# A change to a kernel

A Trainium2 kernel in raw Bass. Each change is traced through the code before it is run; then its result is given, and at the end why.

## The inputs

From the reference program:

~~~python
D_MODEL = 1024
BATCH = 1
SEQ = 512
DEPTH = 1
CHUNK = 64
GROUP_W = 512
N_GROUPS = 3
D_MIX = N_GROUPS * GROUP_W
H_A = 4
DH_A = GROUP_W // H_A
CONV_K = 4
POOL_WINDOWS = (2, 4, 8, 16)
N_POOL = len(POOL_WINDOWS)
DC_B = GROUP_W // N_POOL
H_C = 4
DH_C = GROUP_W // H_C
N_MEM = 256
EPS = 1e-6
_SIZES = (2 * GROUP_W, GROUP_W, GROUP_W, GROUP_W, 2 * H_A, GROUP_W, GROUP_W, GROUP_W, GROUP_W)
N_IN = sum(_SIZES)
_OFFS = tuple(int(v) for v in np.cumsum(_SIZES)[:-1])
SG_CHUNK = 128
SG_WIDTH = D_MODEL
SG_GROUPS = 8
SG_GROUP_DIM = SG_WIDTH // SG_GROUPS
GLA_HEADS = 4
GLA_KEY_DIM = D_MODEL // 2
GLA_VAL_DIM = D_MODEL
GLA_HEAD_K = GLA_KEY_DIM // GLA_HEADS
GLA_HEAD_V = GLA_VAL_DIM // GLA_HEADS
GLA_GATE_RANK = 16
GLA_GATE_TEMP = 16.0
GLA_CHUNK = 64
D_FF = 4 * D_MODEL
LN_EPS = 1e-5
DEEPNORM_ALPHA = (2.0 * DEPTH) ** 0.25
DEEPNORM_BETA = (8.0 * DEPTH) ** -0.25
D_IN = sum(SPLITS)
SPLIT_POINTS = [int(s) for s in np.cumsum(SPLITS)[:-1]]
def setup_inputs(seed=0):
    out = dict(first_inputs(seed))
    for name, value in second_inputs(seed + 1).items():
        if name != "x":
            out[name + "_2"] = value
    return out
def setup_inputs(seed=0):
    import zlib
    import numpy as np
    out = dict(_drawn_inputs(seed))
    spreads = {}
    factors = {'conv_b': 8.0,
     'mem_norm_g': 8.0,
     'b_in_2': 6.169,
     'sg_ln_g_2': 53.465,
     'sg_ln_b_2': 200.0,
     'sg_b_s_2': 6.223,
     'gla_w_gate2_2': 3.219,
     'gla_b_gate_2': 7.963,
     'gla_norm_g_2': 6.806,
     'ln1_b_2': 2.818,
     'ln2_b_2': 2.738,
     'pool_scale': 2.736,
     'mlstm_norm_g': 2.744}
    for name, (base, spread) in spreads.items():
        noise = np.random.default_rng([zlib.crc32(name.encode()), seed]).standard_normal(out[name].shape)
        drawn = base * np.exp(spread * noise) if base else spread * noise
        out[name] = __import__('jax').numpy.asarray(drawn.astype(out[name].dtype))
    for name, factor in factors.items():
        out[name] = (out[name] * factor).astype(out[name].dtype)
    return out
~~~

## The kernel

This version passes the check below. Parts that the changes do not touch are left out, as marked.

~~~python
import numpy as np
P = 128
S = 512
D = 1024
TT = S // P
KC = D // P
NMEM = 256
MT = NMEM // P
H = 4
GW = 512
RMS_EPS = 1e-6
LN_EPS = 1e-5
SCALE = float(P) ** -0.5
ALPHA = 2.0 ** 0.25
LEVELS = 7
WINDOWS = (2, 4, 8, 16)
K1 = 1024
DV = 256
PAD = 8
ML_OFF = (0, 512, 896, 1152)
def block_list(a):
    w_in, w_kv, w_out = a["w_in"][0], a["w_mem_kv"][0], a["w_out"][0]
    w_in2, w_out2, w_ff1, w_ff2 = a["w_in_2"][0], a["w_out_2"][0], a["w_ff1_2"][0], a["w_ff2_2"][0]
    def chunks(w):
        return w.rearrange("(k p) n -> p k n", p=P)
    blocks = []
    def fm(name, w, c0, width):
        for c in range(c0, c0 + width, 256):
            blocks.append(("fm", name, chunks(w)[:, :, c:c + 256]))
    def tm(name, w, c0, width, groups):
        for c in range(c0, c0 + width, 512):
            for g in groups:
# ... lines 33 to 38 stand in the diff
    tm("o", w_in, 3 * GW, GW, (0, 1))
    z_a = 4 * GW
    u = 5 * GW + 2 * H
    fm("qc", w_in, u + 2 * GW, GW)
    fm("z_a", w_in, z_a, GW)
    fm("z_c", w_in, u + 3 * GW, GW)
    fm("u", w_in, u, GW)
    fm("z_b", w_in, u + GW, GW)
    tm("w_out", w_out, 0, D, (0, 2, 1))
    low = 5 * D
    fm("q2", w_in2, 2 * D, 256)
    blocks.append(("fm", "low", chunks(w_in2)[:, :, low:low + P]))
# ... lines 51 to 62 left out
def two_blocks(nc, a, out, x1_spill):
# ... lines 64 to 71 left out
    blocks = block_list(a)
# ... lines 73 to 76 left out
    first = {name: of[0] for name, of in steps.items()}
# ... lines 78 to 81 left out
    def at(name, shape, offset, dt=f32):
        return nc.alloc_sbuf_tensor_at(name, shape, dt, offset=offset)
    def place(name, shape, dt=f32, size=4):
        n = int(np.prod(shape[1:])) * size
        t = at(name, shape, top[0], dt)
        top[0] += (n + 31) // 32 * 32
        return t
    RAW = [place(f"w_raw{i}", [P, 2048]) for i in range(2)]
    WH = [place(f"w_hi{i}", [P, 2048], f32r) for i in range(2)]
    WL = [place(f"w_lo{i}", [P, 2048], f32r) for i in range(2)]
    XS = top[0]
    top[0] += 32 * K1
    TH = place("act_t_hi", [P, KC, S], f32r)
    TL = place("act_t_lo", [P, KC, S], f32r)
    A = top[0]
    top[0] += 88 * K1 + 64
    IDENT = place("ident", [P, P])
    TRIU = place("triu", [P, P])
# ... lines 100 to 110 stand in the diff
    RST = place("rstd", [P, 16])
    RTMP = place("rstd_tmp", [P, 16])
    G8 = place("gates", [P, TT, 2 * H])
    LF = place("log_f", [P, TT, H])
# ... lines 115 to 120 left out
    SSUM = place("row_sum", [P, H])
    BN = place("bn", [P, TT, 2, 6])
    MV = place("mean_var", [P, TT, 2])
    ETOT = place("exp_total", [P, H * TT])
# ... lines 125 to 134 stand in the diff
    PP = [at(f"mlstm_p{i}", [P, 1280], XS + 8 * K1 + 5 * K1 * i) for i in range(2)]
    HM = [at(f"mlstm_h{i}", [P, TT, P], XS + 18 * K1 + 2 * K1 * i) for i in range(2)]
    SQ = at("mlstm_sq", [P, TT, P], XS + 22 * K1)
    QC = at("q_c", [P, H, S], XS + 24 * K1)
# ... lines 139 to 148 left out
    Y = at("y", [P, 12, S], A + 16 * K1)
# ... lines 150 to 158 left out
    UP = at("u_padded", [P, 4, PAD + S], A + 40 * K1)
# ... lines 160 to 163 left out
    WSR = at("w_s_rows", [P, 8, P], A)
# ... lines 165 to 169 left out
    R = at("r_silu", [P, KC, S], A + 56 * K1)
# ... lines 171 to 179 left out
    L1G = at("ln1_g_all", [P, D], A + 72 * K1)
    L1B = at("ln1_b_all", [P, D], A + 76 * K1)
    L2G = at("ln2_g_all", [P, D], A + 80 * K1)
# ... lines 183 to 189 stand in the diff
    with ctx:
        bank = [ctx.enter_context(nc.psum_tensor(f"bank{b}", [P, 512], f32)) for b in range(8)]
        def sem(name):
            return ctx.enter_context(nc.semaphore(name))
        w_loaded = [sem(f"w_loaded{i}") for i in range(2)]
        w_hi, w_lo, w_used = sem("w_hi_done"), sem("w_lo_done"), sem("w_block_used")
# ... lines 196 to 203 stand in the diff
                                                                ("poolw", "bv", "ws", "sg", "bs", "ln1", "ln2"))
# ... lines 205 to 211 stand in the diff
        ml_arg, ml_exp, ml_ss, ml_h = sem("mlstm_arg"), sem("mlstm_exp"), sem("mlstm_ss"), sem("mlstm_h_done")
        max_done, probs_done = sem("softmax_max"), sem("probs_normed")
        pooled, yb_done, x1_done = sem("pooled"), sem("yb_done"), sem("x1_done")
        lg_min, lg_softplus = sem("logit_min"), sem("logit_softplus")
        lv_arg, lv_exp, lv_qk = sem("level_arg"), sem("level_exp"), sem("level_operands")
        av_gelu, vhat_done, vh_ready, ga_sig, gb_sig = (sem(s) for s in
                                                        ("av_gelu", "vhat_done", "vh_ready", "ga_sigmoid", "gb_sigmoid"))
        qc_exp, qcum_done, kd_arg, kd_exp, kd_done, etot_done = (sem("gla_" + s) for s in
                                                                ("qcum_exp", "qcum", "kdec_arg", "kdec_exp", "kdec", "exp_total"))
        m_ready = sem("m_ready")
        centered = sem("ln_centered")
        ln_var, h1_done, h2_done, f1_done = sem("ln_var"), sem("h1_done"), sem("h2_done"), sem("f1_done")
        pool_chain, dve_chain, act_chain = sem("pool_chain"), sem("dve_chain"), sem("act_chain")
        block = ctx.enter_context(nc.Block())
        turn, uses, block_done = {}, [0] * 8, {}
        def full(eng, key):
            b, u = turn[key]
            eng.wait_ge(bank_full[b], u + 1)
            return bank[b]
        def free(ins, key):
            ins.then_inc(bank_free[turn[key][0]], 1)
        def drained(eng, key):
            b, u = turn[key]
# ... lines 235 to 248 stand in the diff
        LV = first["v2"]
        GO = LV + 2 * LEVELS + 4
        SG = first["a_u"] + 4
        PAIRED = (WO + 5, WO2 + 3)
        E_WO2 = 6
        E_FF2 = E_WO2 + 4
# ... lines 255 to 257 left out
        def _(pe):
# ... lines 259 to 267 left out
            def three(dst, lh, ll, rh, rl, start, stop):
                pe.matmul(dst, lh, rh, start=start, stop=False)
                pe.matmul(dst, lh, rl, start=False, stop=False)
                return pe.matmul(dst, ll, rh, start=False, stop=stop)
            def fm_block(n, xh, xl, tokens=S, chunk_ready=None):
                wh, wlo = weights(n, (WH, WL))
                pe.wait_ge(w_lo, n + 1)
                for t in range(wh.shape[2] // P):
                    key = ("fm", n, t)
                    dst = take(t, key)[:, 0:tokens]
                    for k in range(KC):
                        if chunk_ready and t == 0:
                            chunk_ready(k)
                        last = three(dst, wh[:, k, tile_of(t)], wlo[:, k, tile_of(t)], xh[:, k, :], xl[:, k, :],
                                     k == 0, k == KC - 1)
                    give(last, key)
                b, u = turn[key]
                block_done[n] = (bank_full[b], u + 1)
# ... lines 286 to 306 left out
            def tm_block(n, g, groups, lhs, tiles=TT):
                wh, wlo = weights(n, (WH, WL))
                pe.wait_ge(w_lo, n + 1)
# ... lines 310 to 322 left out
                else:
                    n_used[0] += 1
                    last.then_inc(w_used, 1)
# ... lines 326 to 332 stand in the diff
                    if j == 0:
                        pe.wait_ge(w_lo, n + b)
                        pe.wait_ge(x_lo, e + b + 1)
# ... lines 336 to 351 left out
            def staged(slot):
                h, l = quarters(XH[slot][:, :]), quarters(XL[slot][:, :])
                return lambda kk: (h[:, kk, :], l[:, kk, :])
            def resident(h, l, g):
                return lambda kk: (h[:, 4 * g + kk, :], l[:, 4 * g + kk, :])
            def turn_four(src, b, key):
                dst = take(b, key)
                for i in range(4):
                    last = pe.transpose(dst[:, tile_of(i)], src(i), IDENT[:, :])
                give(last, key)
            def turn_mem():
                pe.wait_ge(ident_in, 16)
                pe.wait_ge(mem_normed, MT)
                for c in range(KC):
# ... lines 366 to 368 left out
                    for j in range(MT):
                        q = (c % 2) * NMEM + j * P
# ... lines 371 to 389 stand in the diff
                pe.wait_ge(ones_set, 1)
                pe.wait_ge(tables_in, 16 * 4)
                dst = take(6, "F")
                for j in range(TT):
                    for i in range(j + 1):
                        last = pe.matmul(dst[:, H * j:H * j + H], (TRIU if i == j else ONES)[:, :], LF[:, i, :],
                                         start=i == 0, stop=i == j)
                give(last, "F")
            def g_rows():
                pe.wait_ge(g_done, 1)
                dst = take(7, "g_rows")
                for j in range(TT):
                    last = pe.transpose(dst[0:H, tile_of(j)], GG[:, j, :], IDENT[:, :])
                give(last, "g_rows")
            def m_all(h, b):
                pe.wait_ge(m_done, 1)
                dst = take(b, ("m_all", h))
                give(pe.matmul(dst[:, :], NSEL[:, h, :], MROW[:, :], start=True, stop=True), ("m_all", h))
            def m_columns():
                dst = take(7, "m_columns")
                for j in range(TT):
                    last = pe.transpose(dst[:, H * j:H * j + H], MROW[:, tile_of(j)], IDENT[0:H, 0:H])
                give(last, "m_columns")
            def mlstm_scores(h):
                pe.wait_ge(qk_done, 8)
                for i, b, c0 in ((0, 2, 0), (1, 3, 0), (3, 3, 384), (2, 4, 0)):
                    key = ("ms", h, b)
                    if i != 3:
                        take(b, key)
                    last = pe.matmul(bank[b][:, c0:c0 + S - i * P], QK[:, 4 + h, tile_of(i)], QK[:, h, i * P:S],
                                     start=True, stop=True)
                    if i != 1:
                        give(last, key)
            def mlstm_sums(h):
                for b in (2, 3, 4):
                    drained(pe, ("ms", h, b))
                if h == 0:
                    for j in range(TT):
                        drained(pe, ("tm", first["v"], j))
                pe.wait_ge(ones_set, 2)
                for j in range(TT):
                    key, c = ("num", h, j // 2), j % 2 * (P + 1)
                    if j % 2 == 0:
                        dst = take(5 + j // 2, key)
                    for i in range(j + 1):
                        w = ML_OFF[i] + (j - i) * P
                        last = pe.matmul(dst[:, c:c + P + 1], PP[h % 2][:, w:w + P], V[:, i, h, :], start=i == 0, stop=i == j)
                    if j % 2:
                        give(last, key)
            def mlstm_turn(h):
                pe.wait_ge(ml_h, h + 1)
                turn_four(lambda j: HM[h % 2][:, j, :], 7, ("hT", h))
# ... lines 442 to 511 left out
            def gla_out(j):
                if j == 0:
                    for h in range(H):
                        drained(pe, ("lv", LEVELS - 1, h // 2))
                        drained(pe, ("kdT", h))
                        for half in range(2):
                            drained(pe, ("tm", first["v2"] + 2 * half, h))
# ... lines 519 to 538 left out
            def gla_turn(j):
                for i in range(2):
                    drained(pe, ("o2", j, i))
                for i in range(2):
                    turn_four(lambda c: OJ[:, tile_of(4 * i + c)], 6 + i, ("oT", j, i))
# ... lines 544 to 550 stand in the diff
                    drained(pe, ("wsT", 0))
                    drained(pe, ("wsT", 1))
# ... lines 553 to 557 left out
            def turn_row(name, done, j):
                pe.wait_ge(done, j + 1)
# ... lines 560 to 577 stand in the diff
                if n == WO - 1: pool_mix()
# ... lines 579 to 587 left out
            for n in range(ff1_0):
# ... lines 589 to 598 left out
                elif name == "km":
                    fm_block(n, MEMH, MEML, NMEM, (lambda k: drained(pe, ("memT", k // 2))) if i == 0 else None)
                elif name == "vm":
                    tm_block(n, i, 2, resident(MEMH, MEML, i), MT)
                elif name in ("w_out", "w_out2"):
                    g = len(WO_GROUPS) if name == "w_out" else 2
                    pe.wait_ge(x_lo, i + 1 + (0 if name == "w_out" else E_WO2))
                    tm_block(n, i % g, g, staged(i % 2))
# ... lines 607 to 613 stand in the diff
            with pe.Fori(0, 7) as i:
                for b in range(2):
                    n = ff1_0 + 2 + b
                    wh, wlo = weights(n, (WH, WL))
                    pe.wait_ge(w_lo, i * 2 + (n + 1))
# ... lines 619 to 630 left out
            for half in range(2):
                n0, e0, used0 = ff2_0 + 8 * half, E_FF2 + 8 * half, n_used[0]
                def group(g, more=0):
                    wh, wlo = weights(n0 + g, (WH, WL))
                    lhs = staged(g % 2)
                    pe.wait_ge(w_lo, more + (n0 + g + 1))
                    pe.wait_ge(x_lo, more + (e0 + g + 1))
# ... lines 638 to 666 left out
        def _(act):
# ... lines 668 to 671 left out
                act.wait_ge(act_chain, links[0])
# ... lines 673 to 682 stand in the diff
                act.dma_start(IDENT[:, :], a["c_ident"]).then_inc(ident_in, 16)
                act.dma_start(VC[:, :], a["vector_columns"]).then_inc(columns_in, 16)
            def mean_squares(dst, src, c, before=0):
                if before:
                    act.wait_ge(squared, before)
                act.activation(dst, src, ACT.Square, scale=1 / 32, accum_out=SSQ[:, c:c + 1]).then_inc(squared, 1)
            def gates_softplus():
                drained(act, "gates")
                link(act.activation(GT1[:, :, :], G8[:, :, H:2 * H], ACT.Abs))
                link(act.activation(GT1[:, :, :], GT1[:, :, :], ACT.Exp, scale=-1.0))
                act.activation(GT1[:, :, :], GT1[:, :, :], ACT.Ln, bias=1.0).then_inc(softplus_done, 1)
            def copy_m(h):
                b = full(act, ("m_all", h))
                free(act.activation(MB[:, h, :], b[:, :], ACT.Copy), ("m_all", h))
            def den_floor():
                drained(act, "m_columns")
                act.activation(FLOOR[:, :, :], FLOOR[:, :, :], ACT.Exp, scale=-1.0).then_inc(floor_done, 1)
# ... lines 700 to 739 left out
            def rows_hi(name, j):
                for i in range(2):
                    b = full(act, (name, j, i))
                    act.activation(TH[:, 4 * i:4 * i + 4, tile_of(j)], quarters(b[:, :]), ACT.Copy).then_inc(t_hi, 1)
            def side(n):
                if n == 0:
# ... lines 746 to 761 stand in the diff
                if n == LG: logits_softplus()
# ... lines 763 to 777 left out
            def drain(n):
                name, i = name_of(n)
                fm = [(("fm", n, t), 2 * i + t) for t in range(2)]
# ... lines 781 to 784 left out
                if name in ("vm", "v", "o") and i == 1:
                    dst, f = {"vm": (VM, ACT.Copy), "v": (V, ACT.Copy), "o": (O, ACT.Sigmoid)}[name]
                    for j in range(MT if name == "vm" else TT):
                        b = full(act, ("tm", n - 1, j))
                        to, src = (dst[:, j, :, 0:P], quarters(b[:, :])) if name == "v" else (dst[:, j, :], b[:, :])
                        free(act.activation(to, src, f), ("tm", n - 1, j))
                if name in ("q", "k"):
                    c0 = 4 if name == "k" else 0
                    for key, c in fm:
                        b = full(act, key)
                        act.activation(QK[:, c0 + c, :], b[:, :], ACT.Identity, bias=col(C_CB + c0 + c),
                                       scale=col(C_CW + 24 + c0 + c)).then_inc(conv_first, 1)
                    for key, c in fm:
                        drained(act, key)
                        act.activation(QK[:, c0 + c, :], QK[:, c0 + c, :], ACT.Silu).then_inc(qk_done, 1)
# ... lines 800 to 805 left out
                if name == "w_out" and i == 5:
                    def squares(j):
                        drained(act, ("tm", n - 2, j))
                        mean_squares(SINK[:, :], RES[:, j, :], 6 + j, MT + TT + j)
# ... lines 810 to 816 stand in the diff
                    rows_hi("x1T", 2)
# ... lines 818 to 823 left out
                if name in ("a_u", "g_a", "r", "g_b"):
                    for key, c in fm:
# ... lines 826 to 828 left out
                        if name == "g_a":
                            act.activation(b[:, :], b[:, :], ACT.Sigmoid, bias=col(C_B2G + c)).then_inc(ga_sig, 1)
                        if name == "r":
                            if c == 0:
                                full(act, ("sg", 7))
                            free(act.activation(R[:, c, :], b[:, :], ACT.Silu, bias=col(C_B2 + 32 + c)), key)
                        if name == "g_b":
                            act.activation(b[:, :], b[:, :], ACT.Sigmoid, bias=col(C_B2G + 8 + c)).then_inc(gb_sig, 1)
# ... lines 837 to 844 stand in the diff
                name, i = name_of(n + 1)
                if name == "w_out":
                    if i == 0: drained(act, ("hT", H - 1))
                    if i == 1: drained(act, ("yc", TT - 1))
                    if i == 2: act.wait_ge(yb_done, 4)
                    g, src = WO_GROUPS[i % 3], Y
                elif name == "w_out2":
                    act.wait_ge(m_ready, 4 if i == 0 else 8)
# ... lines 853 to 861 stand in the diff
            for j in range(MT):
# ... lines 863 to 865 left out
            act.wait_ge(columns_in, 16)
            for c in range(KC):
                full(act, ("memT", c // 2))
# ... lines 869 to 878 stand in the diff
                    act.wait_ge(bank_full[t], more + (f0[t] + m + 1))
                    q = (2 * m + t) % 4 * S
                    act.activation(F1[:, group, q:q + S], bank[t][:, :], ACT.Relu).then_inc(bank_free[t], 1)
# ... lines 882 to 894 left out
            for half in range(2):
                n0 = ff2_0 + 8 * half
                for g in (1, 2):
# ... lines 898 to 900 left out
                    split_x(g % 2, F1[:, g, :])
                with act.Fori(0, 2) as i:
# ... lines 903 to 913 stand in the diff
            def link(ins):
# ... lines 915 to 917 left out
            def lower(dst, src, hi):
                return dve.tensor_tensor(dst, src, hi.bitcast(f32), ALU.subtract)
# ... lines 920 to 933 stand in the diff
                dve.tensor_tensor(LF[:, :, :], LF[:, :, :], GT1[:, :, :], ALU.subtract).then_inc(logf_done, 1)
            def gates_g():
                b = full(dve, "F")
                free(dve.tensor_copy(FS[:, :, :], b[:, 0:TT * H].rearrange("p (a b) -> p a b", a=TT)), "F")
                drained(dve, "F")
                dve.tensor_tensor(GG[:, :, :], G8[:, :, 0:H], FS[:, :, :], ALU.subtract).then_inc(g_done, 1)
            def running_max():
                b = full(dve, "g_rows")
                free(dve.tensor_copy(GROW[:, :], b[0:H, :]), "g_rows")
                drained(dve, "g_rows")
                dve.tensor_tensor_scan(MROW[:, :], GROW[:, :], GROW[:, :], 0.0, ALU.max, ALU.max).then_inc(m_done, 1)
            def m_sum():
                b = full(dve, "m_columns")
                free(dve.tensor_tensor(FLOOR[:, :, :], FS[:, :, :], b[:, 0:TT * H].rearrange("p (a b) -> p a b", a=TT),
                                       ALU.add), "m_columns")
            def conv_taps(c, key):
                dve.wait_ge(conv_first, c + 1)
                b = full(dve, key)
                for back in (1, 2, 3):
                    ins = dve.scalar_tensor_tensor(QK[:, c, back:S], b[:, 0:S - back], col(C_CW + 8 * (3 - back) + c),
# ... lines 954 to 957 left out
            def mlstm_weights(h):
                p = PP[h % 2]
                drained(dve, ("m_all", h))
# ... lines 961 to 966 left out
                for i in range(TT):
                    c = slice(ML_OFF[i], ML_OFF[i] + P)
                    ins = dve.tensor_tensor(p[:, c], p[:, c], TRIU[:, :], ALU.mult)
                link(ins)
                for i, b, c0 in ((0, 2, 0), (1, 3, 0), (3, 3, 384), (2, 4, 0)):
# ... lines 972 to 974 left out
                    ins = dve.scalar_tensor_tensor(p[:, c], bank[b][:, c0:c0 + w], SCALE, p[:, c], ALU.mult, ALU.mult)
                    if i != 1:
                        free(ins, ("ms", h, b))
            def mlstm_out(h):
# ... lines 979 to 987 left out
                for i in range(2):
                    ins = dve.tensor_tensor(RDEN[:, 2 * i:2 * i + 2], sums[i][:, :, P], RDEN[:, 2 * i:2 * i + 2], ALU.max)
# ... lines 990 to 1003 left out
            def mlstm_y(h):
                b = full(dve, ("hT", h))
                drained(dve, fm_key("z_a", h))
                free(dve.scalar_tensor_tensor(Y[:, h, :], b[:, :], col(C_MN + h), Y[:, h, :], ALU.mult, ALU.mult), ("hT", h))
# ... lines 1008 to 1026 left out
            def pool_window(g):
# ... lines 1028 to 1030 left out
                src, w = UP[:, g, :], 1
                while w < WINDOWS[g]:
                    dst = PW[w.bit_length() % 2][:, :]
                    link(dve.tensor_tensor(dst[:, PAD:], src[:, PAD:], src[:, PAD - w:PAD + S - w], ALU.add))
                    src, w = dst, 2 * w
# ... lines 1036 to 1104 left out
            def gla_norm(j):
# ... lines 1106 to 1112 left out
                if j < TT - 1:
                    dve.wait_ge(etot_done, 1)
                    for h in range(H):
                        b = full(dve, ("kv", j, h // 2))
                        src = b[:, (h % 2) * DV:(h % 2 + 1) * DV]
                        if j == 0:
                            ins = dve.tensor_copy(STATE[:, h, :], src)
                        else:
                            ins = dve.scalar_tensor_tensor(STATE[:, h, :], STATE[:, h, :], ETOT[:, h * TT + j:h * TT + j + 1],
# ... lines 1122 to 1124 left out
            def gla_y(j, i):
# ... lines 1126 to 1128 left out
                for cc in range(4):
# ... lines 1130 to 1133 left out
                    ins = dve.scalar_tensor_tensor(r, b[:, tile_of(cc)], col(C_GN + c), r, ALU.mult, ALU.mult)
# ... lines 1135 to 1154 left out
            def w_s_lower():
                for j in range(TT):
                    drained(dve, ("tm", first["v2"] + 2, j))
# ... lines 1158 to 1161 left out
            def sg_gate(i):
                if i == 0:
                    dve.wait_ge(bs_in, 16)
                for g in (2 * i, 2 * i + 1):
# ... lines 1166 to 1169 left out
                    free(dve.tensor_tensor(U[:, g, :], U[:, g, :], b[:, :], ALU.mult), ("sg", g))
            def side(n):
                if n == 0:
# ... lines 1173 to 1196 stand in the diff
                        dve.memset(PW[i][:, 0:PAD], 0.0)
                if 0 <= n - AT - 2 < TT: mem_y(n - AT - 2)
# ... lines 1199 to 1224 left out
            def rows_lo(name, j, t0):
                for i in range(2):
                    dve.wait_ge(t_hi, t0 + 2 * j + i + 1)
# ... lines 1228 to 1236 left out
            def scale_rows(j, r, b, c, done):
                dve.wait_ge(centered, c + j + 1)
                dve.wait_ge(rstd_done, r + j + 1)
                dve.scalar_tensor_tensor(RES[:, j, :], RES[:, j, :], RST[:, j:j + 1], b[:, :], ALU.mult, ALU.add).then_inc(done, 1)
# ... lines 1241 to 1246 stand in the diff
                if name == "z_b" and i == 1:
                    pool_y()
                if name == "w_out" and i == 2:
                    for j in range(TT):
                        add_half(n - 2, 0, 1.0, j)
                if name == "w_out" and i == 5:
                    dve.wait_ge(fg_in, 16)
# ... lines 1254 to 1257 left out
                    for j in range(2):
                        add_half(n - 2, 1, 1.0, j)
# ... lines 1260 to 1266 stand in the diff
                    scale(3)
                    rows_lo("x1T", 2, 2 * KC)
                    rows_lo("x1T", 3, 2 * KC)
# ... lines 1270 to 1314 left out
                if name == "w_out2" and i == 3:
                    dve.wait_ge(ln1_in, 32)
                    r0, t0 = MT + TT + H + 3 * TT, 2 * KC + 2 * TT
                    for j in range(2):
                        center_rows(n - 1, j, L1G, TT)
# ... lines 1320 to 1326 stand in the diff
                    scale_rows(3, r0, L1B, 0, h1_done)
                    rows_lo("h1T", 2, t0)
                    rows_lo("h1T", 3, t0)
            def stage(n):
# ... lines 1331 to 1342 stand in the diff
                dve.tensor_scalar(MEM[:, j, :], MEM[:, j, :], RST[:, j:j + 1], None, ALU.mult).then_inc(mem_normed, 1)
            split(0)
            for c in range(KC):
                dve.wait_ge(t_hi, (c | 1) + 1)
                q = (c % 2) * NMEM
                ins = dve.scalar_tensor_tensor(MEML[:, c, :], bank[4 + c // 2][:, q:q + NMEM], col(C_MEMN + c),
                                               MEMH[:, c, :].bitcast(f32), ALU.mult, ALU.subtract)
# ... lines 1350 to 1359 stand in the diff
                    dve.wait_ge(bank_free[t], more + (f0[t] + m + 1))
                    q = (2 * m + t) % 4 * S
                    f = F1[:, group, q:q + S]
# ... lines 1363 to 1373 left out
            for half in range(2):
                n0, e0 = ff2_0 + 8 * half, E_FF2 + 8 * half
                for g in (1, 2):
                    split(n0 + g)
                    split_x(g % 2, e0 + g, F1[:, g, :])
                with dve.Fori(0, 2) as i:
# ... lines 1380 to 1388 stand in the diff
                        add_half(n0, 0, ALPHA, j)
# ... lines 1390 to 1395 left out
        def _(pool):
# ... lines 1397 to 1407 left out
            def load_all(dst, src, s):
                pool.dma_start(dst, src.partition_broadcast(P)).then_inc(s, 16)
# ... lines 1410 to 1443 left out
            def v_gain(j):
                link(pool.tensor_tensor(VH[:, j, :], VH[:, j, :], SGG[:, :], ALU.mult))
                pool.tensor_tensor(VH[:, j, :], VH[:, j, :], SGB[:, :], ALU.add).then_inc(vh_ready, 1)
# ... lines 1447 to 1457 left out
            pool.wait_ge(m_ready, KC)
# ... lines 1459 to 1467 left out
        def _(sp):
            def load(n, src, more=0):
                if n >= 2:
                    sp.wait_ge(w_lo, more + (n - 1))
                k, c = blocks[n][2].shape[1:]
                sp.dma_start(RAW[n % 2][:, 0:k * c].rearrange("p (k c) -> p k c", c=c), src).then_inc(w_loaded[n % 2], 16)
# ... lines 1474 to 1484 stand in the diff
            sp.dma_start(PINV[:, :, :], a["c_pool_edge"].partition_broadcast(P)).then_inc(tables_in, 16)
            sp.dma_start(MASKF[:, :, :], a["c_masks"]).then_inc(masks_in, 16)
# ... lines 1487 to 1493 stand in the diff
                for b in range(2):
                    load(ff1_0 + b, up[i * 2 + b], i * 2)
# ... lines 1496 to 1500 left out
            for j in range(TT):
                sp.wait_ge(h2_done, j + 1)
                sp.dma_start(out[0, j * P:j * P + P, :], RES[:, j, :]).then_inc(stored, 16)
            sp.wait_ge(stored, 16 * TT)
def constants():
    s, t = np.arange(P)[:, None], np.arange(P)[None, :]
    masks = np.zeros((P, LEVELS + 1, P), np.float32)
    for l in range(LEVELS):
        half = P >> (l + 1)
# ... lines 1510 to 1515 left out
    return {"c_ident": (s == t).astype(np.float32), "c_triu": (s <= t).astype(np.float32),
            "c_triu16": ((s <= t) / 16).astype(np.float32), "c_masks": masks, "c_nsel": nsel,
            "c_pool_edge": edge.astype(np.float32)}
def vector_columns(i):
# ... lines 1520 to 1527 stand in the diff
    from concourse import mybir
# ... lines 1529 to 1539 left out
~~~

## The check

Each version is built for the chip and then run in the instruction-level simulator with its race detector on. The run must end, and the outputs must be finite and agree with the reference within bounds. A version can fail by a data race, a semaphore race, a deadlock, NaN or inf, wrong values, a read of memory that it has not written, or a refusal by the build. The simulator fills memory that was never written with NaN and refuses most reads of bytes that still belong to an earlier tile. The race detector takes semaphore waits and drains, with what follows from them, as order. Queue order serves between TensorE's matmuls and transposes, except in the row-tile case below; on another engine it does not order a compute instruction's write after an earlier compute instruction's read, whatever the distance. It also counts as data races, when nothing orders them, two engines on one PSUM bank and 32-partition quadrant, reads included; two matmuls from different row tiles of one tiling mode into one bank and quadrant; and two Pool instructions in which different Q7 cores both read or both write the same 16 partitions, the cores being counted from each operand's start partition. A wait on an engine's compute instruction covers its earlier compute instructions. Most reads of SBUF or PSUM bytes last written under another tensor's name are refused, padding included.

## Change 1, to the kernel above

~~~diff
--- before.py
+++ after.py
@@ -33,6 +33,7 @@
                 blocks.append(("tm", name, chunks(w)[:, 4 * g:4 * g + 4, c:c + 512]))
     fm("km", w_kv, 0, GW)
     tm("vm", w_kv, GW, GW, (0, 1))
+    blocks.append(("fm", "gates", chunks(w_in)[:, :, 5 * GW:5 * GW + P]))
     fm("q", w_in, 0, GW)
     fm("k", w_in, GW, GW)
     tm("v", w_in, 2 * GW, GW, (0, 1))
@@ -100,11 +101,7 @@
     TRI16 = place("triu_16th", [P, P])
     ONES = place("ones", [P, P])
     MASK = place("level_masks", [P, LEVELS + 1, P], u8, 1)
-    VC = place("vector_columns_sb", [P, P + 1])
-    WG = place("w_gates", [P, KC, 2 * H])
-    WGH = place("w_gates_hi", [P, KC, 2 * H], f32r)
-    WGL = place("w_gates_lo", [P, KC, 2 * H], f32r)
-    BG = place("b_gates_all", [P, 2 * H])
+    VC = place("vector_columns_sb", [P, P + 2])
     PINV = place("pool_edge", [P, 4, 16])
     NHALF = place("minus_half", [P, 16])
     SSQ = place("mean_squares", [P, 16])
@@ -125,10 +122,15 @@
     assert top[0] <= 229344, top[0]
     XH = [at(f"x_hi{i}", [P, 2048], XS + 8 * K1 * i, f32r) for i in range(2)]
     XL = [at(f"x_lo{i}", [P, 2048], XS + 16 * K1 + 8 * K1 * i, f32r) for i in range(2)]
+    XH.append(at("x_hi2", [P, 2048], A + 56 * K1, f32r))
+    XL.append(at("x_lo2", [P, 2048], A + 16 * K1, f32r))
+    WH.append(at("w_hi2", [P, 2048], A + 40 * K1, f32r))
+    WL.append(at("w_lo2", [P, 2048], A + 48 * K1, f32r))
     MEMH = at("mem_t_hi", [P, KC, NMEM], XS, f32r)
     MEML = at("mem_t_lo", [P, KC, NMEM], XS + 8 * K1, f32r)
     MEM = at("mem", [P, MT, D], XS + 16 * K1)
     MASKF = at("level_masks_loaded", [P, LEVELS + 1, P], XS + 26 * K1)
+    GATES_T = at("gates_t", [2 * H, S], XS + 20 * K1)
     GROW = at("g_rows", [H, S], XS + 16 * K1)
     MROW = at("m_rows", [H, S], XS + 18 * K1)
     MB = at("minus_m_all", [P, H, S], XS)
@@ -183,7 +185,7 @@
     L2B = at("ln2_b_all", [P, D], A + 84 * K1)
     F1 = at("ff_hidden", [P, 8, 2048], A + 16 * K1)
     C_NORM, C_MEMN, C_CW, C_CB, C_MN, C_PS = 0, 8, 16, 48, 56, 60
-    C_B2, C_B2G, C_GN, C_LOW = 64, 64 + 40, 64 + 56, P
+    C_B2, C_B2G, C_GN, C_LOW, C_BG = 64, 64 + 40, 64 + 56, P, P + 1
     def col(c):
         return VC[:, c:c + 1]
     ctx = ExitStack()
@@ -196,8 +198,8 @@
         x_hi, x_lo = sem("x_hi_done"), sem("x_lo_done")
         bank_full = [sem(f"bank_full{b}") for b in range(8)]
         bank_free = [sem(f"bank_free{b}") for b in range(8)]
-        ident_in, columns_in, tables_in, masks_in, wg_in, fg_in, wg2_in = (
-            sem(s + "_in") for s in ("ident", "columns", "tables", "masks", "wg", "fg", "wg2"))
+        ident_in, columns_in, tables_in, masks_in, fg_in, wg2_in = (
+            sem(s + "_in") for s in ("ident", "columns", "tables", "masks", "fg", "wg2"))
         mem_in = [sem(f"mem_in{j}") for j in range(MT)]
         x_in = [sem(f"x_in{j}") for j in range(TT)]
         poolw_in, bv_in, ws_in, sg_in, bs_in, ln1_in, ln2_in = (sem(s + "_in") for s in
@@ -205,7 +207,7 @@
         x1_spilled, x1_back, stored = sem("x1_spilled"), sem("x1_back"), sem("stored")
         ones_set, alt_set, zeros_set, masks_set = (sem(s) for s in ("ones_set", "alt_set", "zeros_set", "masks_set"))
         squared, rstd_done = sem("squares_summed"), sem("rstd_done")
-        mem_normed, x_normed, t_hi, wg_hi, wg_lo = (sem(s) for s in ("mem_normed", "x_normed", "turned_hi", "wg_hi", "wg_lo"))
+        mem_normed, x_normed, t_hi = (sem(s) for s in ("mem_normed", "x_normed", "turned_hi"))
         softplus_done, logf_done, g_done, m_done, floor_done = (sem(s) for s in
                                                                 ("softplus_done", "logf_done", "g_done", "m_done", "floor_done"))
         conv_first, qk_done = sem("conv_first_tap"), sem("qk_done")
@@ -235,14 +237,18 @@
             eng.wait_ge(bank_free[b], u + 1)
         def quarters(t):
             return t.rearrange("p (a b) -> p a b", a=4)
+        def slot_of(n):
+            return 2 if n - 1 in PAIRED else n % 2
         def weights(n, pair):
             k, c = blocks[n][2].shape[1:]
-            return tuple(t[n % 2][:, 0:k * c].rearrange("p (k c) -> p k c", c=c) for t in pair)
+            return tuple(t[slot_of(n)][:, 0:k * c].rearrange("p (k c) -> p k c", c=c) for t in pair)
         def tile_of(j):
             return slice(j * P, j * P + P)
         ff1_0, ff2_0 = first["ff1"], first["ff2"]
         WO, WO2 = first["w_out"], first["w_out2"]
         WO_GROUPS = (0, 2, 1)
+        GATES = first["gates"]
+        TURN_X = {2: (0, 1, 2, 3), 3: (4, 5, 6, 7)}
         ML = first["qc"]
         AT = ML + 4
         LG = first["low"] + 1
@@ -326,7 +332,7 @@
                     block_done[n] = (w_used, n_used[0])
             def tm_pair(n, groups, e, turn_one):
                 w = [weights(n - 1 + b, (WH, WL)) for b in range(2)]
-                x = [staged((e + b) % 2) for b in range(2)]
+                x = [staged(0), staged(2)]
                 n0 = n + 1 - groups
                 for b, j in ((0, 0), (0, 1), (1, 0), (0, 2), (1, 1), (0, 3), (1, 2), (1, 3)):
                     g, key = groups - 2 + b, ("tm", n0, j)
@@ -371,19 +377,15 @@
                         last = pe.transpose(bank[b][:, q:q + P], MEM[:, j, tile_of(c)], IDENT[:, :])
                     if c % 2:
                         give(last, key)
-            def turn_x(c0, c1):
-                pe.wait_ge(x_normed, TT)
-                for c in range(c0, c1):
+            def turn_x(chunks):
+                for c in chunks:
+                    pe.wait_ge(x_normed, TT)
                     turn_four(lambda j: XN[:, j, tile_of(c)], 4 + c % 4, ("xT", c))
             def gates():
-                for c in range(4, KC):
-                    drained(pe, ("xT", c))
-                pe.wait_ge(wg_lo, 1)
+                drained(pe, ("fm", GATES, 0))
                 dst = take(6, "gates")
                 for j in range(TT):
-                    for k in range(KC):
-                        last = three(dst[:, 2 * H * j:2 * H * (j + 1)], TH[:, k, tile_of(j)], TL[:, k, tile_of(j)],
-                                     WGH[:, k, :], WGL[:, k, :], k == 0, k == KC - 1)
+                    last = pe.transpose(dst[:, 2 * H * j:2 * H * (j + 1)], GATES_T[:, tile_of(j)], IDENT[0:2 * H, 0:2 * H])
                 give(last, "gates")
             def sum_f():
                 pe.wait_ge(logf_done, 1)
@@ -544,7 +546,7 @@
             def ws_turn():
                 pe.wait_ge(ws_in, 16)
                 for i in range(2):
-                    turn_four(lambda g: WSR[:, 4 * i + g, :], 6 + i, ("wsT", i))
+                    turn_four(lambda g: WSR[:, 4 * i + g, :], i, ("wsT", i))
             def sg_mix(i):
                 if i == 0:
                     pe.wait_ge(vh_ready, TT)
@@ -560,18 +562,16 @@
                 for i in range(2):
                     turn_four(lambda c: RES[:, j, tile_of(4 * i + c)], 6 + i, (name, j, i))
             def side(n):
-                if n == 1: turn_x(0, 2)
-                if n == 2: turn_x(2, 5)
-                if n == 3: turn_x(5, 8)
-                if n == 4: gates()
-                if n == 5: sum_f()
-                if n == 6: g_rows()
-                if n == 7: m_all(0, 6); m_columns()
-                if n == 8: m_all(1, 6); m_all(2, 7)
-                if n == 9: m_all(3, 6)
+                turn_x(TURN_X.get(n, ()))
+                if n == GATES + 1: gates()
+                if n == GATES + 2: sum_f()
+                if n == GATES + 3: g_rows()
+                if n == GATES + 4: m_all(0, 6); m_columns()
+                if n == GATES + 5: m_all(1, 6); m_all(2, 7)
+                if n == GATES + 6: m_all(3, 6)
+                if 0 <= n - ML < H: mlstm_scores(n - ML)
+                if 0 <= n - ML - 1 < H: mlstm_sums(n - ML - 1)
                 if 0 <= n - ML - 3 < H: mlstm_turn(n - ML - 3)
-                if 0 <= n - ML - 1 < H: mlstm_sums(n - ML - 1)
-                if 0 <= n - ML < H: mlstm_scores(n - ML)
                 if 0 <= n - AT - 2 < TT: mem_values(n - AT - 2)
                 if 0 <= n - AT - 1 < TT: probs_turn(n - AT - 1)
                 if 0 <= n - AT < TT: mem_scores(n - AT)
@@ -607,7 +607,7 @@
                 elif blocks[n][0] == "tm":
                     tm_block(n, i % 2, 2, resident(TH, TL, i % 2))
                 else:
-                    fm_block(n, TH, TL)
+                    fm_block(n, TH, TL, S, (lambda k: drained(pe, ("xT", k))) if n == GATES else None)
             fm_block_by_halves(ff1_0, "h1T", h1_done)
             fm_block(ff1_0 + 1, TH, TL)
             u0 = list(uses)
@@ -673,10 +673,10 @@
             def split(n, loads=0, more=0):
                 w = blocks[n][2].shape[1] * blocks[n][2].shape[2]
                 act.wait_ge(w_loaded[n % 2], loads + 16 * (n // 2 + 1))
-                if n >= 2:
+                if n >= 2 and slot_of(n) != 2:
                     s, v = block_done[n - 2]
                     act.wait_ge(s, more + v)
-                act.activation(WH[n % 2][:, 0:w], RAW[n % 2][:, 0:w], ACT.Copy).then_inc(w_hi, 1)
+                act.activation(WH[slot_of(n)][:, 0:w], RAW[n % 2][:, 0:w], ACT.Copy).then_inc(w_hi, 1)
             def split_x(slot, src):
                 act.activation(XH[slot][:, :], src, ACT.Copy).then_inc(x_hi, 1)
             def load_constants():
@@ -746,16 +746,13 @@
                     for j in range(TT):
                         act.wait_ge(x_in[j], 16)
                         mean_squares(XN[:, j, :], RES[:, j, :], MT + j)
-                if n == 2:
-                    act.wait_ge(wg_in, 32)
-                    act.activation(WGH[:, :, :], WG[:, :, :], ACT.Copy).then_inc(wg_hi, 1)
-                for c in {1: (0, 1), 2: (2, 3, 4), 3: (5, 6, 7)}.get(n, ()):
+                for c in TURN_X.get(n, ()):
                     b = full(act, ("xT", c))
                     act.activation(TH[:, c, :], b[:, :], ACT.Copy, scale=col(C_NORM + c)).then_inc(t_hi, 1)
-                if n == 4: gates_softplus()
-                if n == 7: copy_m(0)
-                if n == 8: copy_m(1); copy_m(2); den_floor()
-                if n == 9: copy_m(3)
+                if n == GATES + 1: gates_softplus()
+                if n == GATES + 4: copy_m(0)
+                if n == GATES + 5: copy_m(1); copy_m(2); den_floor()
+                if n == GATES + 6: copy_m(3)
                 if 0 <= n - ML < H: mlstm_exp(n - ML)
                 if 0 <= n - AT - 1 < TT: probs_copy(n - AT - 1)
                 if 0 <= n - AT < TT: softmax_exp(n - AT)
@@ -810,7 +807,6 @@
                     squares(0)
                     squares(1)
                     rows_hi("x1T", 0)
-                    split(n + 1)
                     squares(2)
                     rows_hi("x1T", 1)
                     squares(3)
@@ -837,8 +833,6 @@
                 if name == "w_out2" and i == 3:
                     for j in range(TT):
                         rows_hi("h1T", j)
-                        if j == 0:
-                            split(n + 1)
             def stage(n):
                 if n + 1 >= ff1_0:
                     return
@@ -853,9 +847,10 @@
                     g, src = i % 2, R
                 else:
                     return
-                if i >= 2:
+                slot = 2 if n + 1 in PAIRED else i % 2
+                if i >= 2 and slot != 2:
                     act.wait_ge(*block_done[n - 1])
-                split_x(i % 2, src[:, 4 * g:4 * g + 4, :].rearrange("p a b -> p (a b)"))
+                split_x(slot, src[:, 4 * g:4 * g + 4, :].rearrange("p a b -> p (a b)"))
             load_constants()
             act.wait_ge(ones_set, 1)
             act.activation(SSUM[:, 0:1], ONES[:, 0:1], ACT.Square)
@@ -869,10 +864,12 @@
                 q = (c % 2) * NMEM
                 act.activation(MEMH[:, c, :], bank[4 + c // 2][:, q:q + NMEM], ACT.Copy, scale=col(C_MEMN + c)).then_inc(t_hi, 1)
             for n in range(ff1_0):
-                if n not in PAIRED:
-                    split(n + 1)
+                if n + 1 in PAIRED:
+                    stage(n)
+                split(n + 1)
                 side(n)
-                stage(n)
+                if n + 1 not in PAIRED:
+                    stage(n)
                 drain(n)
             def relus(m, group, more=0):
                 for t in range(2):
@@ -903,11 +900,14 @@
                     for g in (3, 4):
                         split(n0 + g, i * 16, i * 2)
                         split_x(g % 2, F1[:, i * 2 + g, :])
-                split(n0 + 7)
-                split_x(1, F1[:, 7, :])
                 if half == 0:
+                    split(n0 + 7)
+                    split_x(1, F1[:, 7, :])
                     split(n0 + 8)
                     split_x(0, F1[:, 0, :])
+                else:
+                    split_x(2, F1[:, 7, :])
+                    split(n0 + 7)
         @block.vector
         def _(dve):
             links = [0]
@@ -920,14 +920,13 @@
             def split(n, more=0):
                 w = blocks[n][2].shape[1] * blocks[n][2].shape[2]
                 dve.wait_ge(w_hi, more + (n + 1))
-                lower(WL[n % 2][:, 0:w], RAW[n % 2][:, 0:w], WH[n % 2][:, 0:w]).then_inc(w_lo, 1)
+                lower(WL[slot_of(n)][:, 0:w], RAW[n % 2][:, 0:w], WH[slot_of(n)][:, 0:w]).then_inc(w_lo, 1)
             def split_x(slot, e, src, more=0):
                 dve.wait_ge(x_hi, more + (e + 1))
                 lower(XL[slot][:, :], src, XH[slot][:, :]).then_inc(x_lo, 1)
             def gates_logf():
                 b = full(dve, "gates")
-                free(dve.tensor_tensor(G8[:, :, :], b[:, 0:TT * 2 * H].rearrange("p (a b) -> p a b", a=TT),
-                                       BG[:, :].unsqueeze(1).to_broadcast([P, TT, 2 * H]), ALU.add), "gates")
+                free(dve.tensor_copy(G8[:, :, :], b[:, 0:TT * 2 * H].rearrange("p (a b) -> p a b", a=TT)), "gates")
                 drained(dve, "gates")
                 link(dve.tensor_scalar(LF[:, :, :], G8[:, :, H:2 * H], 0.0, None, ALU.min))
                 dve.wait_ge(softplus_done, 1)
@@ -1173,24 +1172,21 @@
                     for j in range(TT):
                         dve.wait_ge(rstd_done, MT + j + 1)
                         dve.tensor_scalar(XN[:, j, :], RES[:, j, :], RST[:, MT + j:MT + j + 1], None, ALU.mult).then_inc(x_normed, 1)
-                if n == 2:
-                    dve.wait_ge(wg_hi, 1)
-                    lower(WGL[:, :, :], WG[:, :, :], WGH[:, :, :]).then_inc(wg_lo, 1)
-                for c in {1: (0, 1), 2: (2, 3, 4), 3: (5, 6, 7)}.get(n, ()):
+                for c in TURN_X.get(n, ()):
                     dve.wait_ge(t_hi, KC + c + 1)
                     free(dve.scalar_tensor_tensor(TL[:, c, :], bank[4 + c % 4][:, :], col(C_NORM + c),
                                                   TH[:, c, :].bitcast(f32), ALU.mult, ALU.subtract), ("xT", c))
-                if n == 4:
+                if n == GATES + 1:
+                    gates_logf()
                     dve.wait_ge(tables_in, 16 * 4)
                     dve.wait_ge(masks_in, 16)
                     dve.tensor_copy(MASK[:, :, :], MASKF[:, :, :]).then_inc(masks_set, 1)
-                    gates_logf()
-                if n == 5: gates_g()
-                if n == 6: running_max()
-                if n == 7: m_sum()
+                if n == GATES + 2: gates_g()
+                if n == GATES + 3: running_max()
+                if n == GATES + 4: m_sum()
+                if 0 <= n - ML < H: mlstm_weights(n - ML)
+                if 0 <= n - ML - 1 < H: mlstm_out(n - ML - 1)
                 if 0 <= n - ML - 3 < H: mlstm_y(n - ML - 3)
-                if 0 <= n - ML - 1 < H: mlstm_out(n - ML - 1)
-                if 0 <= n - ML < H: mlstm_weights(n - ML)
                 if n == AT:
                     dve.memset(UP[:, :, 0:PAD], 0.0)
                     for i in range(2):
@@ -1241,6 +1237,10 @@
             def drain(n):
                 name, i = name_of(n)
                 fm = [(("fm", n, t), 2 * i + t) for t in range(2)]
+                if name == "gates":
+                    key = ("fm", n, 0)
+                    b = full(dve, key)
+                    free(dve.tensor_scalar(GATES_T[:, :], b[0:2 * H, :], VC[0:2 * H, C_BG:C_BG + 1], None, ALU.add), key)
                 if name in ("q", "k"):
                     for key, c in fm:
                         conv_taps(c + (4 if name == "k" else 0), key)
@@ -1260,7 +1260,6 @@
                         scale(j)
                     rows_lo("x1T", 0, 2 * KC)
                     add_half(n - 2, 1, 1.0, 2)
-                    split(n + 1)
                     rows_lo("x1T", 1, 2 * KC)
                     add_half(n - 2, 1, 1.0, 3)
                     scale(2)
@@ -1320,7 +1319,6 @@
                         scale_rows(j, r0, L1B, 0, h1_done)
                     rows_lo("h1T", 0, t0)
                     center_rows(n - 1, 2, L1G, TT)
-                    split(n + 1)
                     rows_lo("h1T", 1, t0)
                     scale_rows(2, r0, L1B, 0, h1_done)
                     center_rows(n - 1, 3, L1G, TT)
@@ -1331,12 +1329,13 @@
                 if n + 1 >= ff1_0:
                     return
                 name, i = name_of(n + 1)
+                slot = 2 if n + 1 in PAIRED else i % 2
                 if name == "w_out":
                     g = WO_GROUPS[i % 3]
-                    split_x(i % 2, i, Y[:, 4 * g:4 * g + 4, :].rearrange("p a b -> p (a b)"))
+                    split_x(slot, i, Y[:, 4 * g:4 * g + 4, :].rearrange("p a b -> p (a b)"))
                 if name == "w_out2":
                     g = i % 2
-                    split_x(i % 2, E_WO2 + i, R[:, 4 * g:4 * g + 4, :].rearrange("p a b -> p (a b)"))
+                    split_x(slot, E_WO2 + i, R[:, 4 * g:4 * g + 4, :].rearrange("p a b -> p (a b)"))
             dve.wait_ge(columns_in, 16)
             for j in range(MT):
                 dve.wait_ge(rstd_done, j + 1)
@@ -1350,10 +1349,12 @@
                 if c % 2:
                     free(ins, ("memT", c // 2))
             for n in range(ff1_0):
-                if n not in PAIRED:
-                    split(n + 1)
+                if n + 1 in PAIRED:
+                    stage(n)
+                split(n + 1)
                 side(n)
-                stage(n)
+                if n + 1 not in PAIRED:
+                    stage(n)
                 drain(n)
             def squares(m, group, more=0):
                 for t in range(2):
@@ -1380,9 +1381,12 @@
                     for g in (3, 4):
                         split(n0 + g, i * 2)
                         split_x(g % 2, e0 + g, F1[:, i * 2 + g, :], i * 2)
-                split(n0 + 7)
-                split_x(1, e0 + 7, F1[:, 7, :])
-                if half == 0:
+                if half == 1:
+                    split_x(2, e0 + 7, F1[:, 7, :])
+                    split(n0 + 7)
+                else:
+                    split(n0 + 7)
+                    split_x(1, e0 + 7, F1[:, 7, :])
                     split(n0 + 8)
                     split_x(0, e0 + 8, F1[:, 0, :])
                     for j in range(TT):
@@ -1474,11 +1478,11 @@
             for j in range(MT):
                 sp.dma_start(MEM[:, j, :], a["mem"][0, j * P:j * P + P, :]).then_inc(mem_in[j], 16)
             load(0, blocks[0][2])
+            load(1, blocks[1][2])
             for j in range(TT):
                 sp.dma_start(RES[:, j, :], a["x"][0, j * P:j * P + P, :]).then_inc(x_in[j], 16)
-            load(1, blocks[1][2])
-            sp.dma_start(WG[:, :, :], a["w_in"][0].rearrange("(k p) n -> p k n", p=P)[:, :, 5 * GW:5 * GW + 2 * H]).then_inc(wg_in, 16)
-            sp.dma_start(BG[:, :], a["b_gates"][0].partition_broadcast(P)).then_inc(wg_in, 16)
+            load(2, blocks[2][2])
+            load(3, blocks[3][2])
             sp.dma_start(TRIU[:, :], a["c_triu"]).then_inc(tables_in, 16)
             sp.dma_start(TRI16[:, :], a["c_triu16"]).then_inc(tables_in, 16)
             sp.dma_start(NSEL[:, :, :], a["c_nsel"]).then_inc(tables_in, 16)
@@ -1487,7 +1491,7 @@
             sp.dma_start(FG[:, :], a["final_norm_g"].partition_broadcast(P)).then_inc(fg_in, 16)
             sp.dma_start(WG2[0:16, :], a["gla_w_gate2_2"][0]).then_inc(wg2_in, 16)
             sp.dma_start(WG2[16:17, :], a["gla_b_gate_2"]).then_inc(wg2_in, 16)
-            for n in range(2, ff1_0):
+            for n in range(4, ff1_0):
                 load(n, blocks[n][2])
             up = a["w_ff1_2"][0].rearrange("(k p) (b c) -> b p k c", p=P, c=256)
             with sp.Fori(0, 8) as i:
@@ -1520,8 +1524,9 @@
     b_in = i["b_in_2"][0]
     low = 5 * D
     rows = [i["norm_g"][0], i["mem_norm_g"][0], i["conv_w"][0].reshape(-1), i["conv_b"][0], i["mlstm_norm_g"][0],
-            i["pool_scale"][0], b_in[:low], b_in[low + 16:], i["gla_norm_g_2"][0], b_in[low:low + 16]]
-    rows = np.concatenate([np.asarray(r) for r in rows] + [np.zeros(P - 16, np.float32)])
+            i["pool_scale"][0], b_in[:low], b_in[low + 16:], i["gla_norm_g_2"][0], b_in[low:low + 16], np.zeros(P - 16, np.float32),
+            i["b_gates"][0], np.zeros(P - 2 * H, np.float32)]
+    rows = np.concatenate([np.asarray(r) for r in rows])
     return rows.reshape(-1, P).T
 def kernel(**inputs):
     import concourse.bacc as bacc
~~~

### Trace

1. The hunks in diff order.
- `block_list`: a 128-column "gates" block after vm. With km 0-1, vm 2-3, GATES = 4, q 5-6, k 7-8, v 9-10, o 11-12, ML = 13, WO = 23.
- WG, WGH, WGL and BG go, and VC gains a column.
- New third slots: XH[2] at A+56K, XL[2] at A+16K, WH[2] at A+40K, WL[2] at A+48K. GATES_T is at XS+20K.
- `C_BG` is added; semaphores wg_in, wg_hi and wg_lo go.
- `slot_of`, GATES and TURN_X are added; `tm_pair` uses `staged(0), staged(2)`.
- PE: `turn_x` takes chunk lists, `gates` becomes transposes, `ws_turn` uses banks 0-1, and `side` is renumbered with the mlstm calls reordered. The gates block waits per chunk.
- ACT and DVE: splits and stages use slot 2 and stage before split for pairs; early splits inside drains go. The ff2 tail of half 1 stages group 7 in slot 2.
- DVE: bias moved into the GATES_T write, and mlstm calls reordered.
- SP: loads reordered. Host: the bias column is added.

2. Gates path. Is GATES_T written before it is read? `drain(GATES)` writes `GATES_T[:, :]`, 8 partitions by 512, from `b[0:2 * H, :]` and frees the key. PE's `gates()` first does `drained(pe, ("fm", GATES, 0))`, then four transposes of [8,128] with an 8x8 identity. MEM also covers XS+20K, and its transposes finished before memT was drained, which lies far behind the gates matmuls. The bias index is P+1 = 129 and VC has 130 columns; host rows are 128 + 1 + 1 columns, since 16+112 and 8+120 each fill one. This closes.

3. TURN_X. n=2 gives chunks 0-3 in banks 4-7, n=3 gives 4-7 in the same banks, each freed by DVE's `TL` subtraction in the same trip. The gates block at n=4 has `drained(pe, ("xT", k))` in its first tile, which covers TH and TL. This closes. The removed wg waits only guarded the removed tensors.

4. SP loads. `load(2)` waits w_lo >= 1 and `load(3)` waits w_lo >= 2. Both come before the tables but after mem and x. DVE reaches `split(0)` after mem_normed and `split(1)` in trip 0 without needing a table. The tables are first needed in trip 5. No cycle follows from the printed lines.

5. mlstm order on PE. The new order in one trip is scores(n-ML), sums(n-ML-1), turn(n-ML-3); the old order was turn, sums, scores. Scores of h take banks 2-4, freed by weights(h-1) in the previous trip, so they do not block. On DVE the order is weights, out(n-ML-1), y(n-ML-3); formerly it was y, out, weights.

6. Does the old order protect HM? HM has two buffers, and `mlstm_turn(h)` reads `HM[h % 2][:, j, :]` after `pe.wait_ge(ml_h, h + 1)`. Take trip n = ML+3 = 16:
- PE runs scores(3), sums(2), then turn(0), which transposes HM[0].
- DVE runs weights(3), then out(2), which produces the head-2 rows that turn(2) later takes from HM[0], then y(0).

Formerly DVE ran y(0) first. Its `full(dve, ("hT", h))` waited for PE's four transposes of HM[0], so out(2) wrote HM[0] only afterwards. Now that wait stands after out(2).

7. Does another wait order turn(0) before out(2)? out(2) depends on the sums of head 2, which PE issues before turn(0). The Trainium skill's TensorE page says matmuls start and complete in program order, so waiting for the sums says nothing of the later turn. Turn(0)'s ml_h >= 1 was met trips ago, so it orders only head 0's writes ahead of the read. Turn(0) may therefore overlap or follow the HM[0] overwrite. Lines 979-987 and 990-1003 of `mlstm_out` are left out; a wait there on hT of h-2 would have been redundant under the old order, and no printed line adds one. At n = ML+4, out(3) meets turn(1) on HM[1] in the same way.

8. PP buffers under the same reorder: weights(3) at n=16 writes PP[1], last read by sums(1), which out(1) consumed in trip 15. This is ordered.

9. Weight slot 2. Pair WO+5 reads blocks 27 and 28 from slots 1 and 0, and block 29 goes to WH[2], with `slot_of(n) != 2` skipping the wait. Block 30 waits for block 28 and block 31 for block 29, so reuse of slots 0 and 1 is covered. No weights deadlock shows.

10. Slot 2 of x against live data. XH[2] at A+56K equals R[:, 0:4], and XL[2] equals Y[:, 0:4]. For w_out2, trip WO2+1 stages i=2 from R[:, 0:4], which ACT and then DVE read. ACT's next trip begins with `stage(n)` for i=3: with slot 2, the `act.wait_ge(*block_done[n - 1])` is skipped. It writes XH[2] over R[:, 0:4] while DVE may still be reading it for `E_WO2 + 2`. No printed wait on x_lo lies between, though parts of ACT's side and drain are left out.

11. The ff2 tail of half 1. F1[:, 5, :] is at A+16K+40K = A+56K, again XH[2]. ACT stages group 5, then `split(n0+6)` waits for block n0+4, then group 6, then `split_x(2, F1[:, 7, :])` overwrites F1[:, 5]. DVE's group-5 read is signalled by x_lo e0+6, which the finish of block n0+4 does not imply. SP's load of n0+6 implies only w_lo n0+5, given before DVE reads F1[:, 5]. This is a second unordered write after a read, with the loop body printed in full.

12. Forecast. The HM overwrite in trip ML+3 comes first, with the x_hi2 overwrites of R and F1 behind it. All are writes with no order against another engine's read, so the race detector should stop the version. Wrong values from HM could also arise, but the detector should meet the race first.

Verdict before the run: it fails with a data race (chance of passing: 4 in 100).

### Result

The version failed with a data race.

~~~text
RaceCondition: Single-core race (core 0)
WRITE(mlstm_h0_98) without proper synchronization with prior op READ(mlstm_h0_98) which is PE instruction #817, but this WRITE is only synchronized with PE instructions through #816.
Prior Instruction I-1102 :  PE Matmult wait:S[bank_free7]>=6 out=[dt.float32@bank7_set:[[512, 128], [1, 128]]] in=[dt.float32@ident_57_set:[[128, 128], [1, 128]], dt.float32@mlstm_h0_98_set:[[512, 128], [1, 128]]] start_tensor_calc=True stop_tensor_calc=True is_transpose=True tile_size=(128, 128) tile_position=(0, 0) 
Current Instruction I-6235 : DVE TensorTensor wait:S[dve_chain]>=37 out=[dt.float32@mlstm_h0_98_set:[[512, 128], [1, 256]]] in=[dt.float32@bank5_set:[[512, 128], [129, 2], [1, 128]], dt.float32@den_74_set:[[4, 128], [1, 2], [0, 128]]] op=AluOpType.mult  update:S[bank_free5]++1
~~~

## Trying a fix

Step 6 found it: the write of `mlstm_h0` (I-6235, `dve_chain` >= 37) is out(2); PE #817 (I-1102, `bank_free7` >= 6) is turn(0)'s read, only #816 being covered. `mlstm_y` must precede `mlstm_out`. Steps 10 and 11 need `x_lo` waits.

~~~diff
--- before.py
+++ after.py
@@ -849,4 +849,6 @@
                     return
                 slot = 2 if n + 1 in PAIRED else i % 2
+                if slot == 2:
+                    act.wait_ge(x_lo, i + (0 if name == "w_out" else E_WO2))
                 if i >= 2 and slot != 2:
                     act.wait_ge(*block_done[n - 1])
@@ -907,4 +909,5 @@
                     split_x(0, F1[:, 0, :])
                 else:
+                    act.wait_ge(x_lo, E_FF2 + 8 * half + 6)
                     split_x(2, F1[:, 7, :])
                     split(n0 + 7)
@@ -1186,6 +1189,6 @@
                 if n == GATES + 4: m_sum()
                 if 0 <= n - ML < H: mlstm_weights(n - ML)
+                if 0 <= n - ML - 3 < H: mlstm_y(n - ML - 3)
                 if 0 <= n - ML - 1 < H: mlstm_out(n - ML - 1)
-                if 0 <= n - ML - 3 < H: mlstm_y(n - ML - 3)
                 if n == AT:
                     dve.memset(UP[:, :, 0:PAD], 0.0)
~~~

`mlstm_y(0)` waits for turn(0) before out(2) writes, and PE reaches that turn without out(2), so no cycle arises. The waits count `x_lo` to 5, 9 and 24, each a DVE subtraction whose ACT half is already issued; they also cover ACT's own reads. The remaining risk is a fault hidden behind the first: the left-out readers of `wsT` in banks 0-1, or left-out tensors under the third slots. Chance of passing: 66 in 100.

The patched version passed the check.

The pass confirms the swap on DVE, the only hunk against a fault that a run had shown; the patched version was not run on a chip. The swap cures the fault and keeps the new PE order, but out(2) now waits for turn(0)'s transposes. It was not the only cure: `mlstm_y` need not come first if `mlstm_out` itself waits with `full(dve, ("hT", h - 2))`, for `h` of 2 and 3, before it writes HM. No run tested the `x_lo` waits alone. The wait for 5 is one above the 4 that covers the `i` = 3 read of `Y[:, 0:4]` before XL[2] overwrites it.

## Why change 1 failed

The deciding rule is the check's: a write on one engine after a read on another needs a wait or a drain, or what follows from them, that covers the read. Before the change, `full(dve, ("hT", h))` in `mlstm_y` gave that wait. The Trainium skill's architecture page says the engines run in parallel and unsynchronised access to the same memory is a real hazard. A chip could therefore transpose head 2's rows as head 0's; no run shows how often.

The trace in hindsight. Step 6 decided it, with step 7, and both hold. They rested partly on the left-out lines of `mlstm_out`; the message settles that doubt, since it shows no wait there that covers the transpose.

Steps 10 and 11 named further overwrites, of R and of F1 by writes to XH[2]. The run stopped earlier, so neither was shown to fail, and step 10 rests on left-out parts of ACT's side and drain. The patched version closes both. Its wait for `x_lo` of 9 covers the DVE read of R for `i` = 2, and its wait for 24 covers the group 5 read of F1 in half 1.

To carry over. When calls inside a software-pipelined trip are reordered, list for each double-buffered tile which wait stood between the old reader and the next writer, and check that it still comes before the write. A wait on an earlier PE result does not cover transposes issued after it.
